# A change to a kernel

A Trainium2 kernel in raw Bass. Each change is traced through the code before it is run; then its result is given, and at the end why.

## The inputs

From the reference program:

~~~python
D_MODEL = 1024
BATCH = 1
SEQ = 256
DEPTH = 1
N_META = 16
CONV_DIM = 512
CONV_WIDTH = 31
N_HEADS = 8
QK_NOPE_DIM = 64
QK_ROPE_DIM = 32
QK_HEAD_DIM = QK_NOPE_DIM + QK_ROPE_DIM
V_HEAD_DIM = 64
Q_LORA_RANK = 256
KV_LORA_RANK = 128
ROPE_THETA = 10000.0
Q_BLOCK = 128
N_BRANCHES = 2
N_EXPERTS = 32
TOP_K = 4
D_FF = 1024
SWIGLU_LIMIT = 7.0
SWIGLU_ALPHA = 1.702
MOE_BLOCK = 256
NORM_EPS = 1e-6
NEG_INF = -1e30
COLS_CONV = 2 * CONV_DIM
COLS_Q = Q_LORA_RANK
COLS_KV = KV_LORA_RANK + QK_ROPE_DIM
COLS_GATE = N_BRANCHES * D_MODEL
IN_COLS = COLS_CONV + COLS_Q + COLS_KV + COLS_GATE
SPLITS = (COLS_CONV, COLS_CONV + COLS_Q, COLS_CONV + COLS_Q + COLS_KV)
kernel_name = 'hybrid_meta_conv_mla_moe_layer'
_drawn_inputs = setup_inputs
def setup_inputs(seed: int = 0) -> dict:
    key = jax.random.key(seed)
    ks = jax.random.split(key, 32)
    f32 = jnp.float32
    def w(k, shape, fan_in):
        return jax.random.normal(k, shape, f32) * (fan_in ** -0.5)
    def gain(k, shape):
        return 1.0 + 0.02 * jax.random.normal(k, shape, f32)
    def bias(k, shape, s=0.02):
        return s * jax.random.normal(k, shape, f32)
    Dp = DEPTH
    return {
        'x': jax.random.normal(ks[0], (BATCH, SEQ, D_MODEL), f32),
        'meta_tokens': jax.random.normal(ks[1], (N_META, D_MODEL), f32),
        'attn_norm_w': gain(ks[2], (Dp, D_MODEL)),
        'w_in': w(ks[3], (Dp, D_MODEL, IN_COLS), D_MODEL),
        'conv_dw_w': w(ks[4], (Dp, CONV_WIDTH, CONV_DIM), CONV_WIDTH),
        'conv_dw_b': bias(ks[5], (Dp, CONV_DIM)),
        'conv_ln_w': gain(ks[6], (Dp, CONV_DIM)),
        'conv_ln_b': bias(ks[7], (Dp, CONV_DIM)),
        'conv_pw2_w': w(ks[8], (Dp, CONV_DIM, D_MODEL), CONV_DIM),
        'q_a_norm_w': gain(ks[9], (Dp, Q_LORA_RANK)),
        'w_q_b': w(ks[10], (Dp, Q_LORA_RANK, N_HEADS * QK_HEAD_DIM), Q_LORA_RANK),
        'kv_a_norm_w': gain(ks[11], (Dp, KV_LORA_RANK)),
        'w_kv_b': w(ks[12], (Dp, KV_LORA_RANK, N_HEADS * (QK_NOPE_DIM + V_HEAD_DIM)), KV_LORA_RANK),
        'q_norm_w': gain(ks[13], (Dp, QK_HEAD_DIM)),
        'k_norm_w': gain(ks[14], (Dp, QK_HEAD_DIM)),
        'w_o_mla': w(ks[15], (Dp, N_HEADS * V_HEAD_DIM, D_MODEL), N_HEADS * V_HEAD_DIM),
        'gate_b': bias(ks[16], (Dp, COLS_GATE)),
        'w_out': w(ks[17], (Dp, D_MODEL, D_MODEL), D_MODEL),
        'ffn_norm_w': gain(ks[18], (Dp, D_MODEL)),
        'router_w': w(ks[19], (Dp, D_MODEL, N_EXPERTS), D_MODEL),
        'router_b': bias(ks[20], (Dp, N_EXPERTS), 0.01),
        'w_gate_up': w(ks[21], (Dp, N_EXPERTS, D_MODEL, 2 * D_FF), D_MODEL),
        'b_gate_up': bias(ks[22], (Dp, N_EXPERTS, 2 * D_FF)),
        'w_down': w(ks[23], (Dp, N_EXPERTS, D_FF, D_MODEL), D_FF),
        'b_down': bias(ks[24], (Dp, N_EXPERTS, D_MODEL)),
    }
def setup_inputs(seed=0):
    import zlib
    import numpy as np
    out = dict(_drawn_inputs(seed))
    spreads = {}
    factors = {'kv_a_norm_w': 3.008,
     'q_norm_w': 4.393,
     'k_norm_w': 3.296,
     'gate_b': 3.162,
     'b_gate_up': 5.309,
     'b_down': 6.093}
    for name, (base, spread) in spreads.items():
        noise = np.random.default_rng([zlib.crc32(name.encode()), seed]).standard_normal(out[name].shape)
        drawn = base * np.exp(spread * noise) if base else spread * noise
        out[name] = __import__('jax').numpy.asarray(drawn.astype(out[name].dtype))
    for name, factor in factors.items():
        out[name] = (out[name] * factor).astype(out[name].dtype)
    return out
~~~

## The kernel

This version passes the check below. Parts that the changes do not touch are left out, as marked.

~~~python
from contextlib import ExitStack
import numpy as np
import concourse.bass as bass
from concourse import mybir
F32 = mybir.dt.float32
BF16 = mybir.dt.bfloat16
I32 = mybir.dt.int32
U32 = mybir.dt.uint32
ALU = mybir.AluOpType
ACT = mybir.ActivationFunctionType
AX_X = mybir.AxisListType.X
P = 128
D = 1024
KD = D // P
SEQ = 256
# ... lines 16 to 18 left out
CT = CONV // P
TAPS = 31
PAD = TAPS - 1 - META
H = 8
# ... lines 23 to 29 left out
E = 32
# ... lines 31 to 34 left out
EXTRA = SEQ * TOPK // SLOTS
GC, GR = 4, 2
DC, DR = 2, 4
PER, RING10 = GC + DC, 10
ROUND = 5
SIDE = [0, 1, 0, 1, 2]
# ... lines 41 to 44 left out
C_ID, C_ONE, C_TRI, C_MASK, C_IOTA, C_RK, C_RQ, C_SEL, C_END = 0, 128, 256, 384, 656, 913, 1009, 1073, 1107
C_ODD = 1105
R_ATTN, R_DWB, R_LNW, R_LNB, R_QA, R_KVA, R_GB, R_FFN, R_END = 0, 8, 12, 16, 20, 22, 23, 39, 47
# ... lines 48 to 68 left out
def bank_plan():
# ... lines 70 to 73 left out
    add("pa", 0, "pa_ready", 1)
# ... lines 75 to 78 left out
    add("par", 5, "par_ready", 1)
# ... lines 80 to 114 left out
def gate_up_piece(n, c):
    if n == E - 1:
        return PER * n - 1 + c
    return PER * n - 2 + c if n else c
def down_piece(n, h):
    if n == E - 1:
        return PER * n + 4 + h
    if n == E - 2:
        return PER * n + 4 + 5 * h
    return PER * n + 8 + h
ORDER = {gate_up_piece(n, c): (n, c) for n in range(E) for c in range(GC)}
ORDER.update({down_piece(n, h): (n, GC + h) for n in range(E) for h in range(DC)})
EARLY = {RING10: [1, 2, None], **{RING10 + i: [2 + i, None] for i in range(1, 2 * GC)}}
EARLY_WORDS = {k: [0, 1024, 2048, 4096] if k == RING10 else [0, 2048, 4096] for k in EARLY}
ALONE = [gate_up_piece(3, 3)]
# ... lines 130 to 136 stand in the diff
        slot, paired = k % RING10, in_pairs(*piece_number(k))
        if not (paired and slot % 2) and k not in ALONE:
            counts[slot] += 16
        table[k] = counts[slot]
        if paired and slot % 2:
            table[k - 1, "pair"] = counts[slot - 1]
    return table, counts
def piece_use(n, h):
    return down_piece(n, h) + 1
def layer(nc, a, out):
    plan, turns = bank_plan()
    ctx = ExitStack()
    with ctx:
        named = {}
        def sem(name):
            named[name] = ctx.enter_context(nc.semaphore(name))
            return named[name]
        GU, DN, W = 16384, 8192, 12248
        arena = ctx.enter_context(nc.sbuf_tensor("arena", [P, 2 * GU + DN + W], F32))
        psum = ctx.enter_context(nc.psum_tensor("psum", [P, 8, 512], F32))
# ... lines 157 to 164 left out
        pair_gu = [grid(slot_at[i], 2 * GR, 2 * FF) for i in range(0, RING10, 2)]
        pair_dn = [grid(slot_at[i], 2 * DR, D) for i in range(0, RING10, 2)]
        slot_dn = [grid(at, DR, D) for at in slot_at]
        RING = 6
        win = [grid(A0 + CHUNK + 2048 * s, KD, 256) for s in range(RING)]
        at = A0
        hnT = grid(at, KD, L); at += KD * L
        qnT = grid(at, 2, SEQ); at += 2 * SEQ
        ckvn = words(at, L); at += L
        sqq = grid(at, 2, SEQ); at += 2 * SEQ
# ... lines 175 to 177 left out
        wo = grid(D0, 4, D)
        pw2 = grid(D0 + 4096, 4, D)
        xpos = grid(B0, 3, D)
        junk = words(B0 + 3072, D)
        head_sq = [words(B0, 3 * H * HD), words(B0 + 3 * H * HD, 2 * H * HD)]
        gT = grid(B0, 16, SEQ)
        hc = grid(B0 + 4096, CT, PAD + L)
        sqc = grid(B0 + 4096, CT, SEQ)
        half_mix = grid(B0 + 5248, 2, SEQ)
        lnsum = grid(B0 + 5760, 2, SEQ)
        rsb = words(B0 + 6272, L)
        rsb2 = words(B0 + 6272 + L, SEQ)
        at = B0 + 8192
# ... lines 191 to 198 left out
        at = W0 + C_END
        par = words(at, R_END); at += R_END
        dw = words(at, TAPS * CT); at += TAPS * CT
        small = words(at, 384); at += 384
        WB = at
# ... lines 204 to 219 left out
        mixT = grid(WB + 1024, KD, SEQ)
        h1 = grid(WB + 3072, 2, D)
        at = WB + 5248
        at += D
        bias_gu = words(at, FF).bitcast(BF16); at += FF
        ov_s = words(at, 320)
        rwt = grid(at, KD, E); at += KD * E
# ... lines 227 to 232 left out
        pick = [words(at + 32 * i, 32).bitcast(BF16) for i in range(ROUND - 1)] + [words(WB + 5184, 32).bitcast(BF16)]; at += 128
        xe = [grid(at, KD, SLOTS), grid(WB + 5504, KD, SLOTS), grid(at + 512, KD, SLOTS)]; at += 1024
        sT = [grid(at, 2, P), grid(WB + 6016, 2, P), grid(at + 256, 2, P)]; at += 512
        fnw = words(at, KD); at += KD
# ... lines 237 to 239 left out
        bias_dn = [words(W0 + C_MASK, 256).bitcast(BF16), tk[:, 128:384].bitcast(BF16)]
        PARTS = 3 * E
        staged = words(slot_at[3], 3 * D)
        xn3 = words(WB, 3072).bitcast(BF16).rearrange("p (t s d) -> p t s d", t=2, s=3)
        remains = xe[0].rearrange("p k s -> p (k s)").rearrange("p (b n) -> p b n", b=2)
        at = WB + 3072
        g_s = words(at, 512); at += 512
        aT = grid(at, 4, P); at += 512
        a_s = words(at, 512); at += 512
        y_s = words(at, 512); at += 512
        sg = y_s
        ysb = grid(slot_at[2], 4, 512)
        x_end = words(slot_at[3], D)
# ... lines 253 to 269 left out
        bank_full = [sem(f"bank_full{b}") for b in range(8)]
        dve_step, act_step, pool_step = sem("dve_step"), sem("act_step"), sem("pool_step")
        in_ident, in_const, in_attn, in_rows, in_cols = (sem(n) for n in ("in_ident", "in_const", "in_attn", "in_rows", "in_cols"))
        in_x = [sem(f"in_x{t}") for t in range(3)]
        in_win = [sem(f"in_win{s}") for s in range(RING)]
        in_wqb, in_wkvb, in_wo, in_pw2 = sem("in_wqb"), sem("in_wkvb"), sem("in_wo"), sem("in_pw2")
        in_norm = sem("in_norm")
        in_wout, in_res, in_router, in_bias = sem("in_wout"), sem("in_res"), sem("in_router"), sem("in_bias")
# ... lines 278 to 283 stand in the diff
                     "kraw_ready qraw_ready ksq_ready qsq_ready khvar_ready khroot_ready qhvar_ready qhroot_ready k_ready q_ready "
                     "kT_ready qT_ready max_ready exp_ready prob_ready probT_ready gT_ready gates_ready oT_ready conv_step "
                     "lnsum_ready lncent_ready lnsq_ready lnvar_ready lnroot_ready lny_ready silu_ready ymix_ready mix_ready "
                     "h1_ready ssq_ready rest_ready h1root_ready hT_ready hT_last "
# ... lines 288 to 294 stand in the diff
        TR = [P, P, META]
        def places(t):
            first = META + t * P if t < 2 else 0
            return slice(first, first + TR[t])
        pieces = ["kv", "q"] + [("c", j) for j in range(CT)] + [("g", j) for j in range(8)]
# ... lines 300 to 302 left out
        piece_at = {name: (i % RING, 16 * sum(len(win_parts[pieces[k]]) for k in range(i % RING, i + 1, RING)))
                    for i, name in enumerate(pieces)}
# ... lines 305 to 315 left out
        def _(sp):
# ... lines 317 to 319 left out
            def load_win(i):
                slot, name = i % RING, pieces[i]
                if i >= RING:
                    sp.wait_ge(*piece_used[pieces[i - RING]])
                src = w_in.rearrange("(k p) c -> p k c", p=P)
                for to, frm, n in win_parts[name]:
                    sp.dma_start(win[slot][:, :, to:to + n], src[:, :, frm:frm + n]).then_inc(in_win[slot], 16)
# ... lines 327 to 344 left out
            for i in range(10, len(pieces)):
                load_win(i)
            def load(e, piece, slot, words=None, landed=None):
                w = weights_gu if piece < GC else weights_dn
                src = w[e:e + 1] if isinstance(e, int) else w[bass.ds(e, 1)]
                if piece < GC:
                    if isinstance(e, int) and e == 0:
                        src = src[:, piece * GR * P:(piece + 1) * GR * P, :].rearrange("a (j p) f -> p (a j) f", j=GR)
                    else:
                        src = src[:, piece // 2 * 4 * P:(piece // 2 + 1) * 4 * P, :].rearrange(
                            "a (p j) f -> p (a j) f", j=4)[:, piece % 2 * GR:(piece % 2 + 1) * GR, :]
                else:
                    h = piece - GC
                    src = src.rearrange("a (p j) f -> p (a j) f", j=2 * DR)[:, h * DR:(h + 1) * DR, :]
                to = slot_gu[slot] if piece < GC else slot_dn[slot]
                if words:
                    width = 2 * FF if piece < GC else D
                    rows_in = slice(words[0] // width, -(-words[1] // width))
                    cols_in = slice(words[0] % width, (words[1] - 1) % width + 1)
                    to, src = to[:, rows_in, cols_in], src[:, rows_in, cols_in]
                sp.dma_start(to, src).then_inc(landed or in_slot[slot], 16)
            def load_early(k):
                for i, value in enumerate(EARLY[k]):
                    if value:
                        sp.wait_ge(S.part_used, value)
                    else:
                        sp.wait_ge(S.used, k - RING10 + 1)
                    load(*piece_number(k), k % RING10, EARLY_WORDS[k][i:i + 2], in_early[k] if value else None)
            def load_pair(e, piece, slot):
                w = weights_gu if piece < GC else weights_dn
                src = w[e:e + 1] if isinstance(e, int) else w[bass.ds(e, 1)]
                if piece < GC:
                    src = src[:, piece // 2 * 4 * P:(piece // 2 + 1) * 4 * P, :].rearrange("a (p j) f -> p (a j) f", j=4)
                else:
                    src = src.rearrange("a (p j) f -> p (a j) f", j=2 * DR)
                to = pair_gu if piece < GC else pair_dn
                sp.dma_start(to[slot // 2], src).then_inc(in_slot[slot], 16)
            def load_last():
                src = weights_dn[E - 1].rearrange("(p j) f -> p j f", j=2 * DR)[:, DR:2 * DR, :]
                slot = (E * PER - 1) % RING10
                for j in range(DR):
                    sp.dma_start(slot_dn[slot][:, j, :], src[:, j, :]).then_inc(in_last[j], 16)
            def load_piece(k):
                load(*piece_number(k), k % RING10)
# ... lines 389 to 415 left out
            def next_pieces(ks, used=0, expert=0):
                for k in ks:
                    e, piece = piece_number(k)
                    paired = in_pairs(e, piece)
                    if k in EARLY:
                        load_early(k)
                        continue
# ... lines 423 to 429 stand in the diff
                    else:
                        load_last()
            period, turns = ROUND * PER, (E - 2) // ROUND
            next_pieces(range(RING10, RING10 + period))
            with sp.Fori(0, turns - 2) as it:
                next_pieces(range(RING10 + period, RING10 + 2 * period), period * it, ROUND * it)
            next_pieces(range(RING10 + period * (turns - 1), PER * E))
            sp.wait_ge(S.used, piece_use(E - 3, DC - 1))
            sp.dma_start(x_end, x[0:P, :]).then_inc(in_end, 16)
            sp.wait_ge(S.overflow_ready, 1)
            count = sp.value_load(ovni[0:1, :], min_val=0, max_val=EXTRA)
            with sp.If(count > 0):
                with sp.Fori(0, count) as j:
                    e = sp.value_load(ove[0:1, bass.ds(j, 1)], min_val=0, max_val=E - 1)
# ... lines 444 to 453 stand in the diff
            nc.gpsimd.memset(small, 1.0).then_inc(S.cols_clear, 1)
            pool.wait_ge(S.cols_clear, 1)
            nc.gpsimd.memset(eps, EPS).then_inc(S.cols_clear, 1)
            nc.gpsimd.memset(idle, 0.0).then_inc(S.cols_clear, 1)
# ... lines 458 to 475 left out
            parts = [(bias_gu, 0, 2 * FF), (bias_dn[0], 2 * FF, 512), (bias_dn[1], 2 * FF + 512, 512)]
            done = 0
            for level in range(3):
                rows_in = slice(0, E * (3 - level))
# ... lines 480 to 492 left out
        def _(pe):
            mm = nc.tensor.matmul
            def fill(job):
# ... lines 496 to 499 left out
                return psum[:, bank, :]
            def filled(job, ins):
                ins.then_inc(bank_full[plan[job][0]], 1)
            def busy(bank, times, n):
# ... lines 504 to 514 stand in the diff
                pe.wait_ge(S.xs_ready, i + 1)
                b = fill(job)
                for k in range(4 if t < 2 else 8):
                    kt = 4 * c + k
                    last = nc.tensor.transpose(b[:, r * k:r * (k + 1)], xpos[0:r, t, kt * P:(kt + 1) * P],
                                               ident[0:r, 0:r])
                filled(job, last)
            def project(b, piece, c0, m, n0, n):
                slot, value = piece_at[piece]
                pe.wait_ge(in_win[slot], value)
                for k in range(KD):
                    last = mm(b, win[slot][:, k, c0:c0 + m], hnT[:, k, n0:n0 + n], start=(k == 0),
                              stop=(k == KD - 1))
# ... lines 528 to 535 left out
            for k in range(KD):
                g = k % 4
                last = mm(b[ROPE * g:ROPE * (g + 1), 0:L], win[piece_at["kv"][0]][:, k, P:P + ROPE], hnT[:, k, :],
# ... lines 539 to 541 left out
            b = fill("par")
            nc.tensor.transpose(b[:, 0:R_END], rows[0:R_END, 0, :], ident[0:R_END, 0:R_END])
            filled("par", nc.tensor.transpose(b[:, 128:128 + TAPS * CT], rows[0:TAPS * CT, 1, :],
                                              ident[0:TAPS * CT, 0:TAPS * CT]))
            b = fill("q")
            for j in range(2):
                last = project(b[:, j * SEQ:(j + 1) * SEQ], "q", P * j, P, META, SEQ)
# ... lines 549 to 555 left out
            filled("ssk", mm(fill("ssk")[:, 0:L], ones, sqk, start=True, stop=True))
            pe.wait_ge(S.squares, 2)
            b = fill("ssq")[:, 0:SEQ]
            for j in range(2):
                last = mm(b, ones, sqq[:, j, :], start=(j == 0), stop=(j == 1))
# ... lines 561 to 564 left out
            for t in range(3):
                for c in range(2):
                    rows_of = ckvn[:, places(t)] if t < 2 else ckvn4
                    filled(("kvb", t, c), mm(fill(("kvb", t, c)), rows_of, wkvb[:, c * 512:(c + 1) * 512], start=True,
# ... lines 569 to 607 left out
            def gate_tile(s, first, last):
                b = fill(("gate", s)) if first == 0 else psum[:, plan["gate", s][0], :]
                slot, value = piece_at["g", s // 2]
                pe.wait_ge(in_win[slot], value)
# ... lines 612 to 620 left out
            def values(p):
# ... lines 622 to 628 left out
                for i in range(2):
                    mm(y[i][:, P:SEQ], v[:, 1, vh[i]], turned[i][:, 2 * P:3 * P], start=False, stop=False,
                       skip_group_check=True)
# ... lines 632 to 673 left out
            def total(t, c):
                return psum[:, 2 * t + c, :]
# ... lines 676 to 684 left out
            def turn_state(part):
                t, c, n = part
                pe.wait_ge(S.h1_ready, OUT_PARTS.index(part) + 1)
# ... lines 688 to 703 left out
            def residual(t, c, first, last):
                mm(total(t, c)[:, first:last], ident, h1[:, t, c * 512 + first:c * 512 + last], start=(first == 0), stop=False,
                   skip_group_check=True)
# ... lines 707 to 721 left out
            filled(("rank", 0), mm(small_bank[:, RANK + E:RANK + 2 * E], ones, maskt[:, 0, :], start=False, stop=False,
                                   skip_group_check=True))
# ... lines 724 to 744 left out
            filled(("rank", 1), mm(small_bank[:, RANK + E:RANK + 2 * E], tri, maskt[:, 1, :], start=False, stop=True,
                                   skip_group_check=True))
            residual(1, 1, 0, 512)
            filled(("xe", 0), gather_first(1, 0, GR))
            gather_first(1, GR, KD).then_inc(S.gathered, 1)
# ... lines 750 to 752 left out
            G, U, X, Y = (psum[:, bank, :] for bank in range(4, 8))
            def gather(n, i):
                pe.wait_ge(S.built, n + 1)
                pe.wait_ge(S.split_ready, 2 * GC)
                pe.wait_ge(S.sT_ready, n)
                for k in range(KD):
                    for t in range(2):
                        for part in range(3):
                            last = mm(X[:, k * SLOTS:(k + 1) * SLOTS], xn3[:, t, part, k * P:(k + 1) * P],
                                      ph[i][:, t, :], start=(t == 0 and part == 0), stop=(t == 1 and part == 2))
# ... lines 763 to 769 left out
            def channels(y, half):
                return y.rearrange("p (q h r) -> p h q r", h=DC, r=DR)[:, half]
            def biases(n, p, first):
# ... lines 773 to 776 left out
                for half in range(2):
                    for o, b in ((0, G), (1, U)):
                        last = mm(b[64 * half:64 * half + 64, :], pick[p][0:PARTS, :],
                                  channels(bias_gu[0:PARTS, o * FF:(o + 1) * FF], half), start=first, stop=not first)
                return last
            def gate_up_part(i, c, piece, first=False, last_stops=True, parts=()):
                slot, loads, early = piece
                pe.wait_ge(in_slot[slot], loads)
                if early:
                    pe.wait_ge(*early)
                for j in range(GR):
                    k = GR * c + j
                    for o, b in ((0, G), (FF, U)):
                        for half in range(2):
                            last = mm(b[64 * half:64 * half + 64, :], xe[i][:, k, :],
                                      channels(slot_gu[slot][:, j, o:o + FF], half),
                                      start=(k == 0 and first), stop=(k == KD - 1 and last_stops))
# ... lines 794 to 796 left out
            def gate_up(n, i, pieces, parts=()):
                pe.wait_ge(S.xe_ready, n + 1)
                for c in range(GC):
                    gate_up_part(i, c, pieces[c], parts=parts).then_inc(S.used, 1)
            def turn_act(n, b=Y):
                pe.wait_ge(S.act_ready, n + 1)
                cols_of = a_s.rearrange("p (q j) -> p j q", j=DR)
                for j in range(DR):
                    last = nc.tensor.transpose(b[:, j * P:(j + 1) * P], cols_of[:, j, :], ident)
                last.then_inc(S.aT_done, 1)
# ... lines 807 to 826 stand in the diff
                                      stop=(h == DC - 1 and j == DR - 1))
                    last.then_inc(S.used, 1)
            def scatter(n, i):
                pe.wait_ge(S.y_ready, n + 1)
                for t in range(2):
                    for c in range(2):
# ... lines 833 to 838 stand in the diff
                early = (in_early[k], 16 * len(EARLY.get(k, [0, 0])) - 16) if k in in_early else None
                return k % RING10, loaded[k] + per_turn[k % RING10] * turn, early
            def gu_of(n, turn=0):
                return [landed(gate_up_piece(n, c), turn) for c in range(GC)]
            def dn_of(n, turn=0):
                return [landed(down_piece(n, h), turn) for h in range(DC)]
            free(4)
            free(5)
            first = SIDE[-1]
            for c in range(GC):
                if c == 2:
                    residual(1, 0, 0, 512)
                    b = fill("cnt")[:, 0:E]
                    mm(b, ones, maskt[:, 0, :], start=True, stop=False)
                    filled("cnt", mm(b, ones, maskt[:, 1, :], start=False, stop=True))
                pe.wait_ge(*((S.xe_half, 1) if c == 0 else (S.xe_ready, 1)))
                if c == GC - 1:
# ... lines 856 to 858 left out
                if c == GC - 1:
                    pe.wait_ge(S.built, 1)
                    pe.wait_ge(S.bias_step, BIAS_STEPS)
                    last = biases(0, ROUND - 1, False)
                last.then_inc(S.used, 1)
            gather(1, SIDE[0])
            biases(1, 0, True)
            def expert(n, u, gu, dn):
                after = SIDE[(u + 1) % ROUND]
                gate_up(n, SIDE[u], gu, [(0, FF)] if u == 0 else [])
                turn(n, SIDE[u])
                turn_act(n - 1)
                gather(n + 1, after)
                down(n - 1, (u - 1) % ROUND, dn)
                biases(n + 1, (u + 1) % ROUND, True)
                scatter(n - 1, SIDE[u - 1])
            rounds = (E - 2) // ROUND
            with pe.Fori(0, rounds - 1) as it:
                for u in range(ROUND):
                    expert(ROUND * it + (1 + u), u, gu_of(1 + u, it), dn_of(u, it))
            for u in range(ROUND):
                n = ROUND * (rounds - 1) + 1 + u
                expert(n, u, gu_of(n), dn_of(n - 1))
            turn_act(E - 2)
            down(E - 2, ROUND - 1, dn_of(E - 2), halves=[0])
            pe.wait_ge(S.xe_ready, E)
            for c in range(GC):
# ... lines 886 to 898 stand in the diff
                with pe.Fori(0, count) as j:
                    n = j + E
                    gather(n, 0)
                    turn(n, 0)
                    pieces = [(GC + k, all_loads[GC + k] + 16 + 16 * j, None) for k in range(PER)]
                    biases(n, 0, True)
# ... lines 905 to 911 stand in the diff
            def full(job):
                bank, turn, _ = plan[job]
                act.wait_ge(bank_full[bank], turn + 1)
                return psum[:, bank, :]
            spare = [0]
# ... lines 917 to 919 left out
            act.dma_start(rows[R_ATTN:R_ATTN + KD, 0, :], a["attn_norm_w"][0].rearrange("(r c) -> r c", c=P)
# ... lines 921 to 924 left out
            for i, t in enumerate((2, 0, 1)):
# ... lines 926 to 932 left out
                f(rsx[:, t:t + 1], ssx[:, t:t + 1], ACT.Sqrt, scale=1.0 / D, bias=eps).then_inc(S.xroot_ready, 1)
            act.wait_ge(S.pa_ready, 1)
            _, t, c = HN_ACT
            b = full(HN_ACT).rearrange("p (k j) -> p k j", k=4)
            for k in range(4):
                last = f(hnT[:, 4 * c + k, places(t)], b[:, k, :], ACT.Copy,
                         scale=par[:, R_ATTN + 4 * c + k:R_ATTN + 4 * c + k + 1])
            last.then_inc(S.hn_act, 1)
            b = full("ckv")
            nc.scalar.copy(ckvn, b[:, 0:L])
            f(sqk, b[:, 0:L], ACT.Square).then_inc(S.squares, 1)
            nc.scalar.copy(kpeT, full("kpe")[:, 0:L]).then_inc(S.kpe_ready, 1)
            b = full("par")
            nc.scalar.copy(par[:, R_DWB:R_END], b[:, R_DWB:R_END])
            nc.scalar.copy(dw, b[:, 128:128 + TAPS * CT]).then_inc(S.par_ready, 1)
            b = full("q").rearrange("p (j n) -> p j n", j=2)
            nc.scalar.copy(qnT, b)
            f(sqq, b, ACT.Square).then_inc(S.squares, 1)
            def conv_gate(j):
                if j >= 2:
                    act.wait_ge(S.convin_ready, j - 1)
                f(sig[:, j % 2, :], full(("cg", j))[:, 0:L], ACT.Sigmoid).then_inc(S.csig_ready, 1)
# ... lines 955 to 961 left out
            for t in range(3):
                for c in range(2):
                    b = full(("kvb", t, c)).rearrange("p (h d) -> p h d", h=4)
                    kv_heads = kk[0:TR[t], t, :].rearrange("p (h d) -> p h d", h=H)[:, 4 * c:4 * c + 4, :]
                    v_heads = v[:, t, :].rearrange("p (h d) -> p h d", h=H)[:, 4 * c:4 * c + 4, :]
                    nc.scalar.copy(kv_heads[:, :, 0:NOPE], b[0:TR[t], :, 0:NOPE])
                    if t == 2:
                        nc.scalar.copy(v_heads[0:64, 0::2, :], b[0:64, 0::2, NOPE:NOPE + VD])
                        nc.scalar.copy(v_heads[64:P, 1::2, :], b[64:P, 1::2, NOPE:NOPE + VD]).then_inc(S.v_ready, 1)
                    else:
                        nc.scalar.copy(v_heads, b[:, :, NOPE:NOPE + VD]).then_inc(S.v_ready, 1)
# ... lines 973 to 1000 left out
            def heads_out(j):
                nc.scalar.copy(oT[:, j, :], full(("ot", j))[:, 0:SEQ]).then_inc(S.oT_ready, 1)
# ... lines 1003 to 1005 left out
            for s in range(2 * H):
# ... lines 1007 to 1015 left out
                if t == 0:
                    nc.scalar.copy(turned[:, 0:P], b[:, 0:P]).then_inc(S.probT_ready, 1)
# ... lines 1018 to 1037 left out
            def square_sum(part):
                t, c, n = OUT_PARTS[part]
                act.wait_ge(S.h1_ready, part + 1)
                f(squares[:, 0:n], h1[:, t, c:c + n], ACT.Square, accum_out=ssq[:, part:part + 1]).then_inc(S.ssq_ready, 1)
            def turned_in(part):
                t, c, n = OUT_PARTS[part]
                b = full(("ht",) + OUT_PARTS[part])[:, 0:n]
                nc.scalar.copy(hT[:, c // P:(c + n) // P, :], b.rearrange("p (k n) -> p k n", n=P)).then_inc(S.hT_ready, 1)
            def root(t, part):
                act.wait_ge(S.ssq_ready, part + 1)
# ... lines 1048 to 1057 left out
            full(("lg", 0))
# ... lines 1059 to 1068 left out
            def high_part(m):
                t, c = m // GC, m % GC
# ... lines 1071 to 1073 left out
            def middle_part(m):
                t, c = m // GC, m % GC
                act.wait_ge(S.remains_ready, m + 1)
                nc.scalar.copy(xn3[:, t, 1, 256 * c:256 * (c + 1)], remains[:, m % 2, :]).then_inc(S.mid_ready, 1)
# ... lines 1078 to 1080 left out
            for m in range(2 * GC):
                middle_part(m)
                if m + 2 < 2 * GC:
                    high_part(m + 2)
            X, Y = psum[:, 6, :], psum[:, 7, :]
            def turned_out(n, i):
                act.wait_ge(S.turned, n + 1)
                nc.scalar.copy(sT[i], X[:, 0:2 * P].rearrange("p (t s) -> p t s", t=2)).then_inc(S.sT_ready, 1)
# ... lines 1089 to 1091 left out
            def act_out(n, b=Y):
                act.wait_ge(S.aT_done, n + 1)
                nc.scalar.copy(aT, b.rearrange("p (c s) -> p c s", c=4)).then_inc(S.aT_ready, 1)
            def result_out(n, last_act=None, b=Y):
                if last_act is not None:
                    act.wait_ge(S.act_ready, last_act + 1)
                nc.scalar.copy(y_s, b).then_inc(S.y_ready, 1)
            turned_out(0, SIDE[-1])
            sigmoid(0)
            with act.Fori(0, (E - 2) // ROUND) as it:
                for u in range(ROUND):
                    n = ROUND * it + (1 + u)
                    turned_out(n, SIDE[u])
                    sigmoid(n)
                    act_out(n - 1)
                    act.wait_ge(S.used, PER * n + 4)
                    result_out(n - 1, n)
            act_out(E - 2)
            turned_out(E - 1, SIDE[0])
            sigmoid(E - 1)
# ... lines 1112 to 1119 stand in the diff
                with act.Fori(0, count) as j:
                    n = j + E
                    turned_out(n, 0)
                    sigmoid(n)
# ... lines 1124 to 1131 stand in the diff
            tt, ts, stt = nc.vector.tensor_tensor, nc.vector.tensor_scalar, nc.vector.scalar_tensor_tensor
            def link(ins):
                chain[0] += 1
                ins.then_inc(dve_step, 1)
                dve.wait_ge(dve_step, chain[0])
            def full(job):
                bank, turn, _ = plan[job]
                dve.wait_ge(bank_full[bank], turn + 1)
                return psum[:, bank, :]
            def scaled(i, t):
# ... lines 1142 to 1144 left out
                for c in range(parts):
                    part = xpos[0:r, t, c * D // parts:(c + 1) * D // parts]
                    ts(part, part, rsx[0:r, t:t + 1], None, ALU.mult).then_inc(S.xs_ready, 1)
            def turned_in(job):
                _, t, c = job
                n, r = 4 if t < 2 else 8, TR[t]
                b = full(job)[:, 0:n * r].rearrange("p (k j) -> p k j", k=n)
                w = par[:, R_ATTN + 4 * c:R_ATTN + 4 * c + n].unsqueeze(2).to_broadcast([P, n, r])
                tt(hnT[:, 4 * c:4 * c + n, places(t)], b, w, ALU.mult).then_inc(S.hn_ready, 1)
            dve.wait_ge(S.cols_clear, 3)
# ... lines 1155 to 1163 stand in the diff
            scaled(2, 1)
            for job in HN_DVE[2:]:
                turned_in(job)
            dve.wait_ge(S.par_ready, 1)
            def conv_in(j):
                b = full(("ca", j))
                dve.wait_ge(S.csig_ready, j + 1)
                tt(hc[:, j, PAD:], b[:, 0:L], sig[:, j % 2, :], ALU.mult).then_inc(S.convin_ready, 1)
            taps = [(2 * pair + i, k) for pair in range(CT // 2) for k in range(TAPS) for i in range(2)]
            tap = iter(enumerate(taps))
            def conv_taps(n):
                for _ in range(n):
# ... lines 1176 to 1179 left out
                    if k == 0:
                        dve.wait_ge(S.convin_ready, j + 1)
                        ins = ts(acc[:, j, :], hc[:, j, 0:SEQ], w, par[:, R_DWB + j:R_DWB + j + 1], ALU.mult, ALU.add)
                    else:
                        dve.wait_ge(S.conv_step, at - 1)
                        ins = stt(acc[:, j, :], hc[:, j, k:k + SEQ], w, acc[:, j, :], ALU.mult, ALU.add)
# ... lines 1186 to 1188 left out
            ts(rsb, full("ssk")[:, 0:L], 1.0 / KVL, EPS, ALU.mult, ALU.add).then_inc(S.lvar_ready, 1)
            ts(rsb2, full("ssq")[:, 0:SEQ], 1.0 / QL, EPS, ALU.mult, ALU.add).then_inc(S.lvar_ready, 1)
            dve.wait_ge(S.lroot_ready, 1)
            link(nc.vector.reciprocal(rsb, rsb))
            link(stt(ckvn, ckvn, par[:, R_KVA:R_KVA + 1], rsb, ALU.mult, ALU.mult))
# ... lines 1194 to 1197 left out
            for j in range(2):
                last = stt(qnT[:, j, :], qnT[:, j, :], par[:, R_QA + j:R_QA + j + 1], rsb2, ALU.mult, ALU.mult)
# ... lines 1200 to 1205 left out
            def rotary(y, tiles, nr, rope, sq_ready):
# ... lines 1207 to 1209 left out
                link(tt(weighted.rearrange("p (g d) -> p g d", d=ROPE), heads[:, :, NOPE:HD],
# ... lines 1211 to 1216 left out
                part = [tmp[:, (2 + i) * n * half:(3 + i) * n * half].rearrange("p (t h d) -> p t h d", t=tiles, h=H)
                        for i in range(4)]
                tt(part[0], w4[:, :, :, 0:half], cos, ALU.mult)
                tt(part[1], w4[:, :, :, half:ROPE], sin, ALU.mult)
                tt(part[2], w4[:, :, :, half:ROPE], cos, ALU.mult)
# ... lines 1222 to 1235 left out
            tt(k_heads, k_heads, hs.unsqueeze(2).to_broadcast([P, 3 * H, HD]), ALU.mult).then_inc(S.k_ready, 1)
# ... lines 1237 to 1267 left out
            def channel_sum(y):
                link(tt(lnsum, y[:, 0:2, :], y[:, 2:4, :], ALU.add))
                tt(lnsum[:, 0, :], lnsum[:, 0, :], lnsum[:, 1, :], ALU.add).then_inc(S.lnsum_ready, 1)
# ... lines 1271 to 1283 left out
            ts(rsb2, full("lnvar")[:, 0:SEQ], 1.0 / CONV, EPS, ALU.mult, ALU.add).then_inc(S.lnvar_ready, 1)
            dve.wait_ge(S.lnroot_ready, 1)
            link(nc.vector.reciprocal(rsb2, rsb2))
            tt(acc, acc, rsb2.unsqueeze(1).to_broadcast([P, CT, SEQ]), ALU.mult).then_inc(S.lny_ready, 1)
# ... lines 1288 to 1306 left out
            def out_part(i):
                t, c, n = OUT_PARTS[i]
                y = h1[:, t, c:c + n]
                tt(y, full(("ho",) + OUT_PARTS[i])[:, 0:n], y, ALU.add).then_inc(S.h1_ready, 1)
            def rest_of(to, part, add):
                dve.wait_ge(S.ssq_ready, part + 1)
# ... lines 1313 to 1346 left out
            def build_rest(e, i, p, base):
# ... lines 1348 to 1352 left out
                nc.vector.tensor_copy(pick[p], sel[:, col].to_broadcast([P, SLOTS])).then_inc(S.built, 1)
# ... lines 1354 to 1357 left out
            G, U, X = psum[:, 4, :], psum[:, 5, :], psum[:, 6, :]
# ... lines 1359 to 1363 left out
            def rows_of(n, i):
                dve.wait_ge(S.gathered, n + 1)
                rows_out(i, 0, KD).then_inc(S.xe_ready, 1)
            def activations(n, used, after=None, first=False):
                dve.wait_ge(S.used, used)
                ts(g_s, G, LIMIT, None, ALU.min).then_inc(S.g_ready, 1)
                if not first:
                    dve.wait_ge(S.aT_done, n)
                ts(a_s, U, LIMIT, -LIMIT, ALU.min, ALU.max).then_inc(S.a_step, 1)
# ... lines 1373 to 1379 left out
                tt(a_s, a_s, sg, ALU.mult).then_inc(S.act_ready, 1)
# ... lines 1381 to 1396 left out
            nc.vector.tensor_copy(hT[:, 7, :], full(("ht",) + OUT_PARTS[4])[:, 0:P]).then_inc(S.hT_last, 1)
# ... lines 1398 to 1404 left out
            rows_out(first, 0, GR, natural, full(("xe", 0))).then_inc(S.xe_half, 1)
            dve.wait_ge(S.gathered, 1)
            rows_out(first, GR, KD, natural).then_inc(S.xe_ready, 1)
# ... lines 1408 to 1410 left out
            build(1, SIDE[0], 0, 0)
            def remains_of(m):
                t, c = m // GC, m % GC
# ... lines 1414 to 1420 left out
            def low_part(m):
                t, c = m // GC, m % GC
                dve.wait_ge(S.mid_ready, m + 1)
                tt(xn3[:, t, 2, 256 * c:256 * (c + 1)], remains[:, m % 2, :], xn3[:, t, 1, 256 * c:256 * (c + 1)],
                   ALU.subtract).then_inc(S.split_ready, 1)
            remains_of(0)
            for m in range(2 * GC):
                if m + 1 < 2 * GC:
                    remains_of(m + 1)
                low_part(m)
            nc.vector.tensor_copy(counts, full("cnt")[:, 0:E]).then_inc(S.cnt_ready, 1)
            activations(0, GC, SIDE[0], first=True)
# ... lines 1433 to 1439 left out
            tt(code, valid, iota[:, 0:96], ALU.mult)
# ... lines 1441 to 1446 left out
            link(tt(turns1, turns1, turns2, ALU.add))
# ... lines 1448 to 1452 left out
            with dve.Fori(0, (E - 2) // ROUND) as it:
                for u in range(ROUND):
                    after = SIDE[(u + 1) % ROUND]
                    build(ROUND * it + (2 + u), after, (u + 1) % ROUND, 0)
                    n = ROUND * it + (1 + u)
                    activations(n, PER * n + 2, after)
            activations(E - 1, PER * (E - 1) + 3)
            dve.wait_ge(S.overflow_ready, 1)
            count = dve.value_load(ovni[0:1, :], min_val=0, max_val=EXTRA)
            with dve.If(count > 0):
                with dve.Fori(0, count) as j:
                    e = dve.value_load(ove[0:1, bass.ds(j, 1)], min_val=0, max_val=E - 1)
                    base = dve.value_load(ovb[0:1, bass.ds(j, 1)], min_val=0, max_val=256 - SLOTS + 1)
                    dve.wait_ge(S.used, PER * j + PER * E)
                    build(e, 0, 0, base)
# ... lines 1468 to 1479 stand in the diff
def kernel(**inputs):
    import concourse.bacc as bacc
    from concourse.bass_utils import run_bass_kernel_spmd
    nc = bacc.Bacc("TRN2", target_bir_lowering=False, num_devices=1)
# ... lines 1484 to 1487 left out
    out = nc.dram_tensor("out_y", (1, SEQ, D), F32, kind="ExternalOutput").ap()
# ... lines 1489 to 1491 left out
~~~

## The check

Each version is built for the chip and then run in the instruction-level simulator with its race detector on. The run must end, and the outputs must be finite and agree with the reference within bounds. A version can fail by a data race, a semaphore race, a deadlock, NaN or inf, wrong values, a read of memory that it has not written, or a refusal by the build. The simulator fills memory that was never written with NaN and refuses most reads of bytes that still belong to an earlier tile. The race detector takes semaphore waits and drains, with what follows from them, as order. Queue order serves between TensorE's matmuls and transposes, except in the row-tile case below; on another engine it does not order a compute instruction's write after an earlier compute instruction's read, whatever the distance. It also counts as data races, when nothing orders them, two engines on one PSUM bank and 32-partition quadrant, reads included; two matmuls from different row tiles of one tiling mode into one bank and quadrant; and two Pool instructions in which different Q7 cores both read or both write the same 16 partitions, the cores being counted from each operand's start partition. A wait on an engine's compute instruction covers its earlier compute instructions. Most reads of SBUF or PSUM bytes last written under another tensor's name are refused, padding included.

## Change 1, to the kernel above

~~~diff
--- before.py
+++ after.py
@@ -130,7 +130,7 @@
 def piece_number(k):
     return ORDER[k]
 def in_pairs(n, c):
-    return n > 2 and (n > 3 or c >= GC) and n < E - 2
+    return n > 2 and (n > 3 or c >= GC) and n < (E - 2 if c < GC else E - 3)
 def loads_of():
     counts, table = [0] * RING10, {}
     for k in range(PER * E):
@@ -278,6 +278,7 @@
         in_slot = [sem(f"in_slot{i}") for i in range(RING10)]
         in_end = sem("in_end")
         in_last = [sem(f"in_last{j}") for j in range(DR)]
+        in_late = sem("in_late")
         in_early = {k: sem(f"in_early{k}") for k in list(EARLY) + ALONE}
         for name in ("cols_clear pads_clear zero_clear pa_ready par_ready hn_act meta_ready xss_ready xroot_ready xs_ready hn_ready "
                      "squares kpe_ready lvar_ready lroot_ready lat_ready csig_ready convin_ready v_ready "
@@ -288,7 +289,7 @@
                      "router_ready logits_ready bound_ready exp_done mask_ready rank_ready place_ready "
                      "hi_ready remains_ready mid_ready split_ready cnt_ready gate_ready overflow_ready bias_step used built gathered "
                      "part_used xe_half xe_ready turned sT_ready g_ready a_step sg_ready act_ready aT_done aT_ready y_ready scattered0 scattered "
-                     "fin_act fin_dve stored").split():
+                     "down_half fin_act fin_dve stored").split():
             sem(name)
         S = type("Semaphores", (), named)
         block = ctx.enter_context(nc.Block())
@@ -423,7 +424,10 @@
                     if paired and piece % 2:
                         continue
                     sp.wait_ge(S.used, used + (k + paired - RING10 + 1))
-                    if paired:
+                    if k == down_piece(E - 2, 1):
+                        load(e, piece, k % RING10, (0, 2 * D))
+                        load(e, piece, k % RING10, (2 * D, 4 * D), in_late)
+                    elif paired:
                         load_pair(expert + e, piece, k % RING10)
                     elif k < PER * E - 1:
                         load(expert + e, piece, k % RING10, landed=in_early[k] if k in ALONE else None)
@@ -444,10 +448,11 @@
                     sp.wait_ge(S.used, PER * j + PER * E)
                     for piece in range(PER):
                         load(e, piece, GC + piece)
-            for i in range(4):
-                sp.wait_ge(*((S.fin_act, 1) if i == 2 else (S.fin_dve, min(i + 1, 3))))
-                sp.dma_start(out[0, (i // 2) * P:(i // 2 + 1) * P, (i % 2) * 512:(i % 2 + 1) * 512], ysb[:, i, :]
-                             ).then_inc(S.stored, 16)
+            for part in range(2):
+                for t in range(2):
+                    sp.wait_ge(S.fin_act if t else S.fin_dve, part + 1)
+                    sp.dma_start(out[0, t * P:(t + 1) * P, part * 512:(part + 1) * 512], ysb[:, 2 * t + part, :]
+                                 ).then_inc(S.stored, 16)
             sp.wait_ge(S.stored, 64)
         @block.gpsimd
         def _(pool):
@@ -504,11 +509,10 @@
                 for _ in range(times):
                     mm(psum[:, bank, 0:n], idle[:, 0:P], idle[:, 0:n], start=True, stop=True)
             pe.wait_ge(S.cols_clear, 3)
-            busy(6, 3, SEQ)
+            busy(6, 4, SEQ)
             pe.wait_ge(in_ident, 16)
             pe.wait_ge(in_attn, 16)
             filled("pa", nc.tensor.transpose(fill("pa")[:, 0:KD], rows[R_ATTN:R_ATTN + KD, 0, :], ident[0:KD, 0:KD]))
-            busy(6, 2, SEQ)
             for i, job in enumerate(HN):
                 _, t, c = job
                 r = TR[t]
@@ -807,20 +811,18 @@
             def down_bias(p, b=Y):
                 for c in range(2):
                     mm(b[64 * c:64 * c + 64, :], pick[p][0:PARTS, :], bias_dn[c][0:PARTS, :], start=True, stop=False)
-            def down(n, p, pieces, halves=range(DC), b=Y, in_pieces=False):
+            def down(n, p, pieces, halves=range(DC), b=Y, late=False):
                 if 0 in halves:
                     pe.wait_ge(S.aT_ready, n + 1)
-                    if not in_pieces:
-                        down_bias(p)
+                    down_bias(p)
                 for h in halves:
                     slot, loads, early = pieces[h]
-                    if h == 0 or not in_pieces:
-                        pe.wait_ge(in_slot[slot], loads)
+                    pe.wait_ge(in_slot[slot], loads)
                     if early:
                         pe.wait_ge(*early)
                     for j in range(DR):
-                        if h and in_pieces:
-                            pe.wait_ge(in_last[j], 16)
+                        if late and j == DR // 2:
+                            pe.wait_ge(in_late, 16)
                         for c in range(2):
                             last = mm(b[64 * c:64 * c + 64, :], aT[:, j, 64 * h:64 * h + 64],
                                       slot_dn[slot][:, j, c * 512:(c + 1) * 512], start=False,
@@ -833,6 +835,52 @@
                         last = mm(total(t, c), sT[i][64 * c:64 * c + 64, t, :], y_s[64 * c:64 * c + 64, :],
                                   start=False, stop=False, skip_group_check=True)
                     last.then_inc(S.scattered if t else S.scattered0, 1)
+            def scatter_more(n, i):
+                pe.wait_ge(S.y_ready, n + 2)
+                for c in range(2):
+                    for t in range(2):
+                        last = mm(total(t, c), sT[i][64 * c:64 * c + 64, t, :], y_s[64 * c:64 * c + 64, :],
+                                  start=False, stop=False, skip_group_check=True)
+                    last.then_inc(S.scattered if c else S.scattered0, 1)
+            def last_columns(y):
+                return y.rearrange("p (b c n) -> p c b n", b=2, c=2)
+            last_y = [G[:, 0:256], U[:, 0:256]]
+            def last_bias():
+                for part in range(2):
+                    for c in range(2):
+                        mm(last_y[part][64 * c:64 * c + 64, :], pick[0][0:PARTS, :],
+                           bias_dn[part][0:PARTS, 256 * c:256 * c + 256], start=True, stop=False)
+            def last_scatter(part, pairs):
+                for t, c in pairs:
+                    last = mm(total(t, part)[:, 256 * c:256 * c + 256], sT[SIDE[0]][64 * c:64 * c + 64, t, :],
+                              y_s[64 * c:64 * c + 64, 256 * part:256 * part + 256], start=False, stop=False,
+                              skip_group_check=True)
+                return last
+            def last_down(pieces):
+                pe.wait_ge(S.aT_ready, E)
+                pe.wait_ge(in_slot[pieces[0][0]], pieces[0][1])
+                for j in range(DR):
+                    w = last_columns(slot_dn[pieces[0][0]][:, j, :])
+                    for part in range(2):
+                        for c in range(2):
+                            last = mm(last_y[part][64 * c:64 * c + 64, :], aT[:, j, 0:64], w[:, c, part], start=False,
+                                      stop=False)
+                last.then_inc(S.used, 1)
+                for part in range(2):
+                    for j in range(DR):
+                        if part == 0:
+                            pe.wait_ge(in_last[j], 16)
+                        w = last_columns(slot_dn[pieces[1][0]][:, j, :])
+                        for c in range(2):
+                            last = mm(last_y[part][64 * c:64 * c + 64, :], aT[:, j, 64:128], w[:, c, part],
+                                      start=False, stop=(j == DR - 1))
+                        if part and j == DR - 2:
+                            pe.wait_ge(S.y_ready, E)
+                            last_scatter(0, [(0, 0), (1, 1)])
+                    last.then_inc(S.used if part else S.down_half, 1)
+                last_scatter(0, [(0, 1), (1, 0)]).then_inc(S.scattered0, 1)
+                pe.wait_ge(S.y_ready, E + 1)
+                last_scatter(1, [(0, 0), (1, 1), (0, 1), (1, 0)]).then_inc(S.scattered, 1)
             loaded, all_loads = loads_of()
             per_turn = [48, 0] * (RING10 // 2)
             def landed(k, turn=0):
@@ -886,13 +934,12 @@
                 gate_up_part(SIDE[0], c, gu_of(E - 1)[c]).then_inc(S.used, 1)
                 if c == 1:
                     turn(E - 1, SIDE[0])
-            down(E - 2, ROUND - 1, dn_of(E - 2), halves=[1])
+            down(E - 2, ROUND - 1, dn_of(E - 2), halves=[1], late=True)
             pe.wait_ge(S.sT_ready, E)
             turn_act(E - 1, X)
-            down_bias(0, G)
+            last_bias()
             scatter(E - 2, SIDE[-1])
-            down(E - 1, 0, dn_of(E - 1), b=G, in_pieces=True)
-            scatter(E - 1, SIDE[0])
+            last_down(dn_of(E - 1))
             pe.wait_ge(S.overflow_ready, 1)
             count = pe.value_load(ovni[0:1, :], min_val=0, max_val=EXTRA)
             with pe.If(count > 0):
@@ -905,7 +952,7 @@
                     gate_up(n, 0, pieces[0:GC])
                     turn_act(n)
                     down(n, 0, pieces[GC:PER])
-                    scatter(n, 0)
+                    scatter_more(n, 0)
         @block.scalar
         def _(act):
             f = nc.scalar.activation
@@ -1112,8 +1159,10 @@
             act.wait_ge(S.used, PER * E - 2)
             result_out(E - 2, E - 1)
             act_out(E - 1, X)
-            act.wait_ge(S.used, PER * E)
-            result_out(E - 1, b=psum[:, 4, :])
+            for part in range(2):
+                act.wait_ge(*((S.used, PER * E) if part else (S.down_half, 1)))
+                at = slice(256 * part, 256 * part + 256)
+                nc.scalar.copy(y_s[:, at], psum[:, 4 + part, 0:256]).then_inc(S.y_ready, 1)
             act.wait_ge(S.overflow_ready, 1)
             count = act.value_load(ovni[0:1, :], min_val=0, max_val=EXTRA)
             with act.If(count > 0):
@@ -1124,8 +1173,9 @@
                     act_out(n)
                     act.wait_ge(S.used, PER * n + PER)
                     result_out(n)
-            act.wait_ge(S.scattered, count + E)
-            nc.scalar.copy(ysb[:, 2, :], psum[:, 2, :]).then_inc(S.fin_act, 1)
+            for part in range(2):
+                act.wait_ge(S.scattered if part else S.scattered0, count + E)
+                nc.scalar.copy(ysb[:, 2 + part, :], psum[:, 2 + part, :]).then_inc(S.fin_act, 1)
         @block.vector
         def _(dve):
             chain = [0]
@@ -1155,9 +1205,9 @@
             dve.wait_ge(in_x[2], 16)
             nc.vector.tensor_tensor_reduce(meta_sq[0:META, :], xpos[0:META, 2, :], xpos[0:META, 2, :], 1.0, 0.0, ALU.mult,
                                            ALU.add, ssx[0:META, 2:3]).then_inc(S.meta_ready, 1)
-            nc.vector.tensor_copy(par[:, R_ATTN:R_ATTN + KD], full("pa")[:, 0:KD]).then_inc(S.pa_ready, 1)
             scaled(0, 2)
             scaled(1, 0)
+            nc.vector.tensor_copy(par[:, R_ATTN:R_ATTN + KD], full("pa")[:, 0:KD]).then_inc(S.pa_ready, 1)
             dve.wait_ge(S.pa_ready, 1)
             turned_in(HN_DVE[0])
             turned_in(HN_DVE[1])
@@ -1468,12 +1518,10 @@
                     dve.wait_ge(S.gathered, j + E + 1)
                     rows_out(0, 0, KD).then_inc(S.xe_ready, 1)
                     activations(j + E, PER * j + PER * E + GC)
-            dve.wait_ge(S.scattered0, count + E)
             dve.wait_ge(in_end, 16)
-            for i in range(2):
-                tt(ysb[:, i, :], psum[:, i, :], x_end[:, 512 * i:512 * (i + 1)], ALU.add).then_inc(S.fin_dve, 1)
-            dve.wait_ge(S.scattered, count + E)
-            nc.vector.tensor_copy(ysb[:, 3, :], psum[:, 3, :]).then_inc(S.fin_dve, 1)
+            for part in range(2):
+                dve.wait_ge(S.scattered if part else S.scattered0, count + E)
+                tt(ysb[:, part, :], psum[:, part, :], x_end[:, 512 * part:512 * (part + 1)], ALU.add).then_inc(S.fin_dve, 1)
 _INS = ["x", "meta_tokens", "attn_norm_w", "w_in", "conv_dw_w", "conv_dw_b", "conv_ln_w", "conv_ln_b", "conv_pw2_w",
         "q_a_norm_w", "w_q_b", "kv_a_norm_w", "w_kv_b", "q_norm_w", "k_norm_w", "w_o_mla", "gate_b", "w_out",
         "ffn_norm_w", "router_w", "router_b", "w_gate_up", "b_gate_up", "w_down", "b_down"]
~~~

### Trace

1. Hunks in order.
- `in_pairs`: the down pieces of expert 29 are no longer paired (slots, `in_slot`).
- New semaphores `in_late` and `down_half`.
- SP: `down_piece(E - 2, 1)` is loaded in two DMAs.
- SP stores: part outer, `t` inner, new waits on `fin_dve` and `fin_act`.
- PE: `busy(6, 4, SEQ)`; the second `busy` is removed.
- `down`: `in_pieces` is replaced by `late`.
- New `scatter_more`, `last_bias`, `last_down`, `last_scatter` (banks 0 to 5, `y_s`, `sT[0]`).
- The PE tail and the overflow loop call them.
- ACT: two half copies into `y_s`; final copies of banks 2 and 3.
- DVE: the `pa` copy moves after two `scaled` calls; final adds of banks 0 and 1.

2. Unpairing. `down_piece(29, h)` is 182 and 183, in slots 2 and 3. Both lie in SP's static range 160 to 191 and in PE's static experts 26 to 30, so `per_turn` is not involved. Piece k raises `used` to k+1. Piece 182 waits for 173, the use of piece 172, and 183 waits for 174, the use of 173. `loads_of` calls the same `in_pairs`, so `counts[3]` gains the 16 that the new load gives. The overflow loop reads `all_loads` of slots 4 to 9 only. `x_end` in slot 3 still waits for `used` 184.

3. Split load. Piece 189 goes to slot 9 after `used` 180. Words (0, 2048) give rows 0:2 and columns 0:1024; (2048, 4096) give rows 2:4 and the same columns. The first raises `in_slot[9]` by the one 16 that the table counts. The second raises `in_late`, which PE waits for at `j == 2`, before row 2 is read. Each DMA has its own semaphore.

4. Are G and U free for `last_bias`? It follows `turn_act(E - 1, X)`, which waits for `act_ready` 32. That increment sits on DVE's last instruction of `activations(31)`, after its reads of G and U. The body of `sigmoid` is left out. `start=True` is given once per bank and 64-partition half, and the two halves use different quadrants, so neither clears the other's bits.

5. Layout. `last_columns` gives `w[:, c, part]` as columns 512·part + 256·c, 256 wide. `bias_dn[part][:, 256c:256c+256]` covers the same columns. The result lies in bank 4+part, partitions 64c to 64c+63. ACT copies it to `y_s[:, 256part:256part+256]`, and `last_scatter` adds it to `total(t, part)[:, 256c:256c+256]`. The columns agree throughout.

6. Counts in the tail.
- `used`: 190 after the late half, 191 after the first loop of `last_down`, 192 after part 1, which is ACT's `PER * E`.
- `y_ready`: 31 after `result_out(30)`, then 32 and 33, which are PE's waits `E` and `E + 1`.
- `scattered0` and `scattered`: 31 after `scatter(30)`, then 32 each.

PE's wait for `y_ready` 32 needs ACT's part 0 copy, which needs `down_half`, already issued. No cycle forms. ACT's write of `y_s[:, 0:256]` waits on `down_half`, a PE instruction later than `scatter(30)`, so that read is covered. ACT reads bank 4 while PE writes bank 5 and banks 0 and 2.

7. Row tiles in `last_scatter`. Both operands, `sT[0][64c:64c+64, t, :]` and `y_s[64c:64c+64, ...]`, start at partition 64c, so c selects the row tile. The output spans all 128 partitions of bank 2t+part. In the old `scatter` the bank was 2t+c, so each bank had one row tile only. Now the bank depends on `part`, and both values of c reach it.

`last_scatter(1, [(0, 0), (1, 1), (0, 1), (1, 0)])` issues:
- bank 1, rows 0 to 63, columns 0:256;
- bank 3, rows 64 to 127, columns 256:512;
- bank 1, rows 64 to 127, columns 256:512;
- bank 3, rows 0 to 63, columns 0:256.

Does anything order the first against the third? The loop in `last_scatter` holds only `mm`. The one wait, `y_ready` 33, precedes all four. The matmul between them has the row tile of the third, and it is itself unordered against the first. The Trainium skill, "PSUM — Partial Sum Buffer", states that different row tiles cannot access one bank at the same time, that software must synchronise them, and that guarding goes by bank and quadrant, not by address. The disjoint columns therefore do not help. The check excludes queue order across row tiles. Banks 1 and 3 each get an unordered pair from one tiling mode on all four quadrants. This code is outside the `If`, so it runs on every input.

8. Part 0 has the same shape. (0,0) writes bank 0 from rows 0 to 63 and (1,1) writes bank 2 from rows 64 to 127. Two 128-row matmuls into U follow, then (0,1) and (1,0) write the same banks from the opposite row tiles, with no wait in between. Whether the 128-row matmuls carry order across is not settled by the printed lines. If they do not, the conflict is met here, slightly earlier, and is of the same kind.

9. Against `scatter(30)`: (1,1) of part 0 writes bank 2 from rows 64 to 127, where `scatter(30)` wrote from rows 0 to 63. The wait for `y_ready` 32 follows from `down_half`, which covers that scatter. Part 1 is covered likewise through `used` 192.

10. Overflow trips. For n = 32, `result_out` raises `y_ready` to 34, which is `n + 2`; the last trip keeps the same offset. `scatter_more` keeps row tile c on bank 2t+c. It raises `scattered0` after banks 0 and 2 and `scattered` after banks 1 and 3. `biases(32, ...)` rewrites G and U after PE's wait for `y_ready` 33, so ACT's reads have ended.

11. Final reads. After `scattered0` reaches count+32, DVE reads bank 0 and ACT reads bank 2; PE then writes only banks 1 and 3. After `scattered`, DVE reads bank 1 and ACT bank 3. Tile 1 received its residual through `residual(1, 0, ...)` and `residual(1, 1, ...)`, so plain copies are right. `ysb` lies in slot 2, last read by piece 182, long covered. Each store waits for `part + 1` on the engine that wrote its block, and four stores give `stored` 64.

12. Start of the kernel. The removed `busy` carried no wait or increment. The moved `pa` copy now follows `scaled(0, 2)` and `scaled(1, 0)`, whose waits are left out. ACT raises `xroot_ready` before its wait on `pa_ready`, and DVE still waits on `pa_ready` before `turned_in` reads `par`. The printed lines show no cycle.

13. Weighing. Counts, layouts and cross-engine orders close. The remaining fault is two row tiles writing one PSUM bank and quadrant in `last_scatter` with no semaphore between them. It is certain in part 1 on every schedule and possible already in part 0. The forecast is a data race reported as a PSUM bank conflict.

Verdict before the run: it fails with a data race (chance of passing: 10 in 100).

### Result

The version failed with a data race.

~~~text
PsumBankConflict: PSUM bank conflict (core 0): PE WRITE(psum) and the earlier PE WRITE(psum) both use PSUM bank 0, partitions 0-31, and nothing orders them: the earlier instruction is PE instruction #4101 and engine PE is only synchronized with PE instructions through #4094. PSUM collision: two Tensor Engine matmuls from different row tiles (stationary operands at SBUF partitions 0 and 64, tiling mode 64x128) write the same PSUM bank quadrant (partitions 0-127 and 0-127) without ordering. The PE array runs different row tiles of one tiling mode concurrently; on trn2 this is NRT error 1004 (PSUM_COLLISION) at 4 or more fp32 columns per matmul and silently wrong sums at 1-2 columns.
Prior Instruction I-2905 :  PE Matmult wait:S[y_ready]>=32 out=[dt.float32@psum_set:[[4096, 128], [1, 256]]] in=[dt.float32@arena_set+47230:[[53208, 64], [1, 256]], dt.float32@arena_set+52606:[[53208, 64], [1, 128]]] start_tensor_calc=False stop_tensor_calc=False tile_size=(64, 128) tile_position=(0, 0) 
Current Instruction I-2909 :  PE Matmult out=[dt.float32@psum_set+256:[[4096, 128], [1, 256]]] in=[dt.float32@arena_set+3452542:[[53208, 64], [1, 256]], dt.float32@arena_set+3457918:[[53208, 64], [1, 128]]] start_tensor_calc=False stop_tensor_calc=False tile_size=(64, 128) tile_position=(64, 0) 
~~~

## Trying a fix

Steps 7 and 8 found this. I-2905 is `(0, 0)` of part 0 in bank 0, behind `y_ready` 32; I-2909 is `(0, 1)`, with no wait after it. The reported bank 0 settles step 8. A semaphore wait must divide the row tiles, in part 1 too.

~~~diff
--- before.py
+++ after.py
@@ -879,7 +879,10 @@
                             last_scatter(0, [(0, 0), (1, 1)])
                     last.then_inc(S.used if part else S.down_half, 1)
+                pe.wait_ge(S.used, PER * E)
                 last_scatter(0, [(0, 1), (1, 0)]).then_inc(S.scattered0, 1)
                 pe.wait_ge(S.y_ready, E + 1)
-                last_scatter(1, [(0, 0), (1, 1), (0, 1), (1, 0)]).then_inc(S.scattered, 1)
+                last_scatter(1, [(0, 0), (1, 1)]).then_inc(S.down_half, 1)
+                pe.wait_ge(S.down_half, 2)
+                last_scatter(1, [(0, 1), (1, 0)]).then_inc(S.scattered, 1)
             loaded, all_loads = loads_of()
             per_turn = [48, 0] * (RING10 // 2)
~~~

`used` 192 comes from a PE instruction after part 0's first pair, so its wait covers both matmuls. In part 1 the first pair raises `down_half` to 2, and its wait covers that pair. The extra increment follows `y_ready` 33, hence ACT's wait for `down_half` 1, so it cannot race. PE has already issued what both new waits need, so no deadlock arises. The remaining risk is a second fault in the final reads or the overflow loop, hidden so far. Chance of passing: 88 in 100.

The patched version passed the check.

The pass confirms that both pairs are now ordered, and the patch cures the fault; the patched version was not run on a chip. In part 0, `pe.wait_ge(S.used, PER * E)` also waits for the last two matmuls into U, which the crossed pair does not need. The `down_half` wait in part 1 covers what precedes it and no later work. Neither wait was tested alone. The halves by `part` and the split loads stay.

## Why change 1 failed

The rule, given by the message and by the Trainium skill, "PSUM — Partial Sum Buffer", is that different row tiles of one tiling mode may not use one bank and quadrant at once, whatever the columns, and that software must synchronise them. The old `scatter` was safe because `total(t, c)` gave each bank a single row tile.

The skill page measured error 1004 for such collisions at four or more columns, so 256 columns can harm a chip. Whether the writes overlap there, across three intervening matmuls in part 0 and one in part 1, is not run.

The trace in hindsight. One detail of step 6 is false, and nothing rests on it: PE writes banks 0 and 2 only after its wait for `y_ready` 32, which ACT's copy out of bank 4 raises, so that read has ended by then. Step 7 decided the case and holds: it saw that the bank of `last_scatter` now follows `part` while `c` picks the row tile. It worked part 1 through, whereas the run stopped earlier, on the pair that step 8 named. The result settles step 8's doubt for the checker: the two 128-row matmuls into U carry no order across; for the chip this is not run. The failing run did not reach the part 1 conflict, and the patched version orders that pair with a wait of its own. Steps 4 and 12 touched left-out lines, the body of `sigmoid` and the waits of `scaled`; the patched version keeps that code unchanged.

To carry over. When a change alters which PSUM bank a row-tiled matmul writes, list bank and operand start partition for every matmul in issue order. Where one bank and quadrant is written from two row tiles, look for a semaphore wait or a drain that orders them, since disjoint columns and intervening full-row matmuls did not count as order here.
